# A change to a kernel

A Trainium2 kernel in Tile. Each change is traced through the code before it is run; then its result is given, and at the end why.

## The reference

~~~python
import numpy as np
def setup_inputs():
    batch, seq_len, d_model = (16, 2048, 256)
    return {'w': np.random.randn(d_model).astype(np.float32) * 0.1, 'u': np.random.randn(d_model).astype(np.float32), 'k': np.random.randn(batch, seq_len, d_model).astype(np.float32), 'v': np.random.randn(batch, seq_len, d_model).astype(np.float32)}
def reference(w: np.ndarray, u: np.ndarray, k: np.ndarray, v: np.ndarray) -> np.ndarray:
    batch, seq_len, d_model = k.shape
    output = np.zeros_like(v)
    for b in range(batch):
        aa = np.zeros(d_model, dtype=np.float32)
        bb = np.zeros(d_model, dtype=np.float32)
        pp = np.full(d_model, -1e+38, dtype=np.float32)
        for t in range(seq_len):
            kk = k[b, t, :].copy()
            vv = v[b, t, :].copy()
            ww = u + kk
            qq = np.maximum(pp, ww)
            e1 = np.exp(pp - qq)
            e2 = np.exp(ww - qq)
            output[b, t, :] = (e1 * aa + e2 * vv) / (e1 * bb + e2 + 1e-08)
            ww = pp - w + kk
            qq = np.maximum(ww, kk)
            e1 = np.exp(ww - qq)
            e2 = np.exp(kk - qq)
            aa = e1 * aa + e2 * vv
            bb = e1 * bb + e2
            pp = qq
    return output.astype(np.float32)
import numpy as _np_drawn
_drawn = setup_inputs
def setup_inputs():
    _np_drawn.random.seed(64133007)
    return _drawn()
~~~

## The kernel

This version passes the check below.

~~~python
from contextlib import ExitStack
import concourse.bass as bass
import concourse.tile as tile
from concourse import bass_utils, mybir
from concourse._compat import with_exitstack
F32 = mybir.dt.float32
F32R = mybir.dt.float32r
BF16 = mybir.dt.bfloat16
ALU = mybir.AluOpType
ACT = mybir.ActivationFunctionType
@with_exitstack
def kernel_body(
    ctx: ExitStack,
    tc: tile.TileContext,
    w: bass.AP,
    u: bass.AP,
    k: bass.AP,
    v: bass.AP,
    out: bass.AP,
):
    nc = tc.nc
    K = tc.keep_in_program_order
    PE, DVE, SC, POOL, SP = nc.tensor, nc.vector, nc.scalar, nc.gpsimd, nc.sync
    B, T, Dm = k.shape
    HS = 64
    TC = 2 * HS
    NST = T // TC
    D = 2 * Dm
    NP = 4 * NST
    RING = 12
    AHEAD = 6
    LAG = 9
    RS = 2.0 ** -20
    CAP = 54.0
    consts = ctx.enter_context(tc.tile_pool(name="consts", bufs=1))
    kpool = ctx.enter_context(tc.tile_pool(name="kpool", bufs=AHEAD))
    vpool = ctx.enter_context(tc.tile_pool(name="vpool", bufs=6))
    vbpool = ctx.enter_context(tc.tile_pool(name="vbpool", bufs=4))
    rpool = ctx.enter_context(tc.tile_pool(name="rpool", bufs=2))
    opool = ctx.enter_context(tc.tile_pool(name="opool", bufs=3))
    small = ctx.enter_context(tc.tile_pool(name="small", bufs=2))
    tiny = ctx.enter_context(tc.tile_pool(name="tiny", bufs=1))
    ps = ctx.enter_context(tc.tile_pool(name="ps", bufs=1, space=bass.MemoryType.PSUM))
    kr_of, vr_of, VB = {}, {}, {}
    def v_mode(n):
        return "dma" if n >= 9 and n % 4 == 2 else "dve"
    def load(n, kq=None, vq=None):
        c, p = divmod(n, 4)
        src = [x[4 * p:4 * p + 4, c * TC:(c + 1) * TC, :].rearrange("n t d -> t n d") for x in (k, v)]
        kr = kpool.tile([128, 4, Dm], F32, tag="kr", name="kr")
        K((kq or POOL).dma_start(out=kr, in_=src[0]))
        kr_of[n] = kr
        if v_mode(n) == "dma":
            vb = vbpool.tile([128, 4, Dm], BF16, tag="vb", name="vb")
            K(POOL.dma_start(out=vb, in_=src[1]))
            VB[n] = vb
        else:
            vr = vpool.tile([128, 4, Dm], F32, tag="vr", name="vr")
            K((vq or POOL).dma_start(out=vr, in_=src[1]))
            vr_of[n] = vr
    def matrix(name, dt):
        return consts.tile([128, 128], dt, tag=name, name=name)
    def fill(ap, value):
        K(DVE.memset(ap.bitcast(F32) if ap.dtype == F32R else ap, value))
    GE, NE = ALU.is_ge, ALU.not_equal
    def select(ap, cmp, fill, base, cm, pattern):
        K(POOL.affine_select(out=ap, in_=ap, pattern=pattern, compare_op=cmp,
                             fill=fill, base=base, channel_multiplier=cm))
    M1, I1, Lx, COf = [matrix(x, F32) for x in ("M1", "I1", "Lx", "COf")]
    wuf = consts.tile([128, 2, Dm], F32, tag="wuf", name="wuf")
    idle = consts.tile([128, D], BF16, tag="idle", name="idle")
    OH = consts.tile([128, 56], BF16, tag="OH", name="OH")
    Sel = consts.tile([128, 3, 2, 2, 4, 2], F32, tag="Sel", name="Sel")
    fill(M1, -1.0)
    fill(wuf, 0.0)
    load(0, SP, SP)
    for r, g0, x in ((0, 0, w), (1, 2, u)):
        K(SC.dma_start(out=wuf.rearrange("(g r) n d -> r g n d", r=32)[r, g0:4], in_=bass.AP(
            tensor=x.tensor, offset=x.offset, ap=[[0, 4 - g0], [0, 2], list(x.ap[0])])))
    K(SC.preload_act_table_set("natural_log_exp_and_others"))
    fill(I1, 0.0)
    fill(idle, 0.0)
    fill(Lx, 1.0)
    select(M1, GE, 0.0, -1, -1, [[1, 128]])
    select(I1, NE, 1.0, 0, -1, [[1, 128]])
    for q in range(2):
        K(POOL.iota(COf[64 * q:64 * q + 64, :], pattern=[[0, 2], [1, HS]], base=-HS // 2 - q, channel_multiplier=0,
                    allow_small_or_imprecise_dtypes=True))
    for g in (2, 3):
        select(COf, NE, 1.0, -32 * g - 1, 1, [[0, 128]])
    select(Lx, GE, 0.0, -1, -1, [[1, 128]])
    for h in range(2):
        select(Lx, NE, 1.0, -(HS * h + HS - 1), 1, [[0, 128]])
    for n in range(1, 3):
        load(n)
    NLE, NLZ, CO = matrix("NLE", F32R), matrix("NLZ", F32R), matrix("CO", F32R)
    K(DVE.tensor_scalar(NLE, M1, 0.5, None, ALU.add))
    for h in range(2):
        fill(NLE[HS * h:HS * h + HS, HS * (1 - h):HS * (2 - h)], 0.0)
    K(DVE.tensor_tensor(NLZ, NLE, I1, ALU.add))
    fill(Sel, 0.0)
    for j, r in ((0, 64), (1, 0), (2, 8)):
        for h in range(2):
            select(Sel[:, j, h], NE, 1.0, -r - h, 1, [[-16, 2], [-2, 4], [-32, 2]])
    for n in range(3, AHEAD):
        load(n)
    fill(OH, 0.0)
    for h in range(2):
        fill(OH[HS * h:HS * h + HS, 24 + h:25 + h], 1.0)
        fill(OH[HS * h:HS * h + 1, 32 + h:33 + h], 1.0)
    K(DVE.tensor_copy(CO, COf))
    for h in range(2):
        fill(Lx[HS * h:HS * h + HS, HS * (1 - h):HS * (2 - h)], 0.0)
    mats = {}
    for name, x, f in (("Id", I1, 1.0), ("IdN", I1, RS), ("L", Lx, 1.0), ("LN", Lx, RS)):
        mats[name] = matrix(name, BF16)
        K(DVE.tensor_single_scalar(mats[name], x, f, op=ALU.mult))
    mats["OH"], mats["Sel"] = OH, Sel.rearrange("p a h n c i -> p (a h) n (c i)")
    WU = consts.tile([128, D], F32R, tag="WU", name="WU")
    K(DVE.tensor_copy(WU, wuf.rearrange("p n d -> p (n d)")))
    EZR = consts.tile([128, 4, RING, 2, D], BF16, tag="EZR", name="EZR")
    KM = {}
    PS = ps.tile([128, 8, D], F32, tag="PS", name="PS")
    DENB, NUMB, MISC = PS[:, 4:6, :], PS[:, 6, :], PS[:, 7, :]
    TURNS = 9
    def half(n, z):
        j = (2 * n + z) % 3 if n < TURNS else z
        return PS[:, 2 * j:2 * j + 2, :]
    def ez(n):
        return EZR[:, :, n % RING]
    def round_k(n):
        km = consts.tile([128, 4, Dm], F32R, tag=f"km{n % 2}", name="km") if n < 2 else KM[n - 2]
        K(DVE.tensor_copy(km, kr_of.pop(n)))
        KM[n] = km
    def logs(n):
        km = KM[n].rearrange("p (i n) d -> p i (n d)", i=2)
        def rows(q):
            for i in range(2):
                g = 32 * (2 * q + i)
                K(PE.matmul(half(n, q)[:, i, :], CO[g:g + 32, :], WU[g:g + 32, :], start=True, stop=False,
                            tile_position=(g, 0), skip_group_check=True))
        def steps(q):
            for i in range(2):
                K(PE.matmul(half(n, q)[:, i, :], (NLE, NLZ)[q], km[:, i, :], start=False, stop=True,
                            skip_group_check=True))
        rows(0)
        rows(1)
        steps(0)
        steps(1)
    def exps(n):
        if n < TURNS:
            for q in range(2):
                K(SC.activation(ez(n)[:, q], half(n, q), ACT.Exp))
        else:
            K(SC.activation(ez(n)[:, 0:2], PS[:, 0:4, :].rearrange("p (q i) x -> p q i x", q=2), ACT.Exp))
    def cast_v(n):
        mode = v_mode(n)
        if mode == "dma":
            return
        vb = vbpool.tile([128, 4, Dm], BF16, tag="vb", name="vb")
        vr = vr_of.pop(n)
        if mode == "act":
            K(SC.activation(vb, vr, ACT.Copy))
        elif mode == "pool":
            K(POOL.tensor_copy(vb, vr))
        else:
            K(DVE.tensor_copy(vb, vr))
        VB[n] = vb
    def times_v(n):
        vb = VB.pop(n).rearrange("p (i n) d -> p i (n d)", i=2)
        K(DVE.tensor_mul(ez(n)[:, 2:4], ez(n)[:, 0:2], vb.unsqueeze(1).broadcast_to([128, 2, 2, D])))
    st = {}
    LL = consts.tile([128, 2, 2 * NST + 2, 32], F32, tag="LL", name="LL")
    A_of = [consts.tile([128, 8, 32], F32, tag=f"A{j}", name=f"A{j}") for j in range(2)]
    AB_of = [consts.tile([128, 2, 2, 32], F32, tag=f"AB{j}", name=f"AB{j}") for j in range(2)]
    CB_of = [consts.tile([128, 4, 128], BF16, tag=f"CB{j}", name=f"CB{j}") for j in range(2)]
    def state_start():
        for t in CB_of:
            K(DVE.memset(t, 0.0))
        K(DVE.memset(LL[:, 1, 1:2, :], 0.0))
        K(DVE.memset(A_of[1][:, 5:6, :], 100.0))
        K(DVE.memset(AB_of[0][:, :, 0, :], 0.0))
    def sums(n):
        c, p = divmod(n, 4)
        t = MISC[:, 0:Dm]
        for o in range(2):
            x = 24 - 16 * o - 2 * p
            for j in range(4):
                q, i = divmod(j, 2)
                K(PE.matmul(t[32 * j:32 * j + 32, :], mats["OH"][:, x:x + 32],
                            ez(n)[:, 2 * q, i, Dm * o:Dm * o + Dm],
                            start=p == 0 and o == 0, stop=p == 3 and o == 1,
                            tile_position=(0, 32 * j), skip_group_check=True))
    def copy_sums(c):
        ts = tiny.tile([128, Dm], F32, tag="ts", name="ts")
        if c == NST - 1:
            K(DVE.tensor_copy(ts, MISC[:, 0:Dm]))
        else:
            K(SC.activation(ts, MISC[:, 0:Dm], ACT.Copy))
        st[c, "ts"] = ts
    def turn(c):
        TS = MISC[:, Dm:Dm + 192].rearrange("p (a n e m) -> p a n e m", a=6, n=2, e=2)
        ts = st.pop((c, "ts"))
        for e in range(2):
            K(PE.matmul(TS[:, :, :, e, :], ts[:, 128 * e:128 * e + 128], mats["Sel"], start=True, stop=True,
                        skip_group_check=True))
        st[c, "TS"] = TS.rearrange("p a n e m -> p a (n e m)")
    def state_logs(c):
        K(SC.activation(LL[:, :, 2 * c + 2:2 * c + 4, :],
                        st[c, "TS"][:, 2:6, :].rearrange("p (a h) x -> p a h x", a=2), ACT.Ln))
    def state_offsets(c):
        A, last = A_of[c % 2], A_of[(c + 1) % 2]
        nF = tiny.tile([128, 2, 32], F32, tag="nF", name="nF")
        K(DVE.scalar_tensor_tensor(nF, LL[:, 1, 2 * c + 1:2 * c + 3, :], -1.0, LL[:, 1, 2 * c + 2:2 * c + 4, :],
                                   ALU.mult, ALU.subtract))
        for h in range(2):
            K(DVE.tensor_add(A[:, 6 + h, :], last[:, 5, :] if h == 0 else A[:, 4, :], nF[:, h, :]))
            K(DVE.scalar_tensor_tensor(A[:, 4 + h, :], LL[:, 0, 2 * c + 2 + h, :], -1.0, A[:, 6 + h, :],
                                       ALU.mult, ALU.min))
        K(DVE.tensor_sub(A[:, 0:2, :], A[:, 4:6, :], A[:, 6:8, :]))
        K(DVE.tensor_scalar(A[:, 2:4, :], A[:, 6:8, :], -1.0, CAP, ALU.mult, ALU.min))
    def state_weights(c):
        G = tiny.tile([128, 6, 32], F32, tag="G", name="G")
        K(SC.activation(G, A_of[c % 2][:, 0:6, :], ACT.Exp))
        st[c, "G"] = G
    def state_chain(c):
        G, TS = st[c, "G"], st.pop((c, "TS"))
        AB = AB_of[c % 2]
        tb = tiny.tile([128, 2, 2, 32], F32, tag="tb", name="tb")
        x = tiny.tile([128, 2, 32], F32, tag="x", name="x")
        K(DVE.tensor_mul(x, AB[:, :, 0, :], G[:, 0, :].unsqueeze(1).broadcast_to([128, 2, 32])))
        K(DVE.tensor_mul(tb, TS[:, 0:4, :].rearrange("p (a h) x -> p a h x", a=2),
                         G[:, 4:6, :].unsqueeze(1).broadcast_to([128, 2, 2, 32])))
        K(DVE.tensor_add(AB[:, :, 1, :], x, tb[:, :, 0, :]))
        CB = CB_of[c % 2]
        K(DVE.tensor_mul(bass.AP(tensor=CB.tensor, offset=CB.offset, ap=[list(CB.ap[0]), [64, 2], [32, 2], [129, 4], [4, 8]]),
                         AB.rearrange("p a h (b m) -> p a h b m", b=4),
                         G[:, 2:4, :].rearrange("p h (b m) -> p h b m", b=4).unsqueeze(1).broadcast_to([128, 2, 2, 4, 8])))
        st[c, "tb"] = tb
    def state_next(c):
        G, tb = st.pop((c, "G")), st.pop((c, "tb"))
        AB, nxt = AB_of[c % 2], AB_of[(c + 1) % 2]
        y = tiny.tile([128, 2, 32], F32, tag="y", name="y")
        K(DVE.tensor_mul(y, AB[:, :, 1, :], G[:, 1, :].unsqueeze(1).broadcast_to([128, 2, 32])))
        K(DVE.tensor_add(nxt[:, :, 0, :], y, tb[:, :, 1, :]))
    def turn_back(c):
        t = MISC[:, Dm:Dm + 128]
        for b in range(4):
            K(PE.matmul(t, CB_of[c % 2][:, b, :], mats["Id"], start=b == 0 and c == NST - 1, stop=b == 3,
                        skip_group_check=True))
        st[c, "CT"] = t
    def inject(c):
        cb = small.tile([128, 128], BF16, tag="cb", name="cb")
        K(DVE.tensor_copy(cb, st.pop((c, "CT"))))
        r0 = 4 * c % RING
        for q in range(2):
            for h in range(2):
                r, x = HS * h + HS - 1, 32 * (2 * q + h)
                K(SP.dma_start(
                    out=EZR[r:r + 1, 2 * (1 - q), r0:r0 + 4, :, :].rearrange("o p i (b x) -> o (p i b) x", b=4),
                    in_=cb[x:x + 32, :]))
    RD, OT = {}, {}
    def den(n):
        for m, q in (("L", 0), ("Id", 1)):
            for i in range(2):
                K(PE.matmul(DENB[:, i, :], mats[m], ez(n)[:, q, i, :], start=q == 0, stop=q == 1,
                            skip_group_check=True))
    def recip(n, between=lambda: None):
        rd = rpool.tile([128, 2, D], F32, tag="rd", name="rd")
        for i in (slice(0, 1), slice(1, 2)) if n == NP - 1 else (slice(0, 2),):
            K(SC.activation(rd[:, i, :], DENB[:, i, :], ACT.Ln, scale=RS))
            between()
            K(SC.activation(rd[:, i, :], rd[:, i, :], ACT.Exp, scale=-1.0))
        RD[n] = rd
    def num(n, bank, i):
        for m, q in (("LN", 2), ("IdN", 3)):
            K(PE.matmul(bank, mats[m], ez(n)[:, q, i, :], start=q == 2, stop=q == 3, skip_group_check=True))
    def mult(n, bank, i):
        if n not in OT:
            OT[n] = opool.tile([128, 4, Dm], F32, tag="ot", name="ot")
        o, rd = OT[n].rearrange("p (i n) d -> p i (n d)", i=2), RD[n]
        K(DVE.tensor_mul(o[:, i, :], bank, rd[:, i, :]))
    def store(n):
        c, p = divmod(n, 4)
        RD.pop(n)
        K(POOL.dma_start(out=out[4 * p:4 * p + 4, c * TC:(c + 1) * TC, :].rearrange("n t d -> t n d"),
                         in_=OT.pop(n)))
    def last_outputs(n, H):
        c, p = divmod(n, 4)
        for i in range(2):
            mult(n, H[:, i, :], i)
            for j, eng in ((0, SP), (1, SC)):
                b = 4 * p + 2 * i + j
                K(eng.dma_start(out=out[b, c * TC:(c + 1) * TC, :], in_=OT[n][:, 2 * i + j, :]))
    later = {}
    for c in range(NST):
        s = 4 * c + 3
        plan = [(s + 1, "act", copy_sums), (s + 1, "pe", turn),
                (s + 2, "act", state_logs), (s + 2, "chain", state_offsets),
                (s + 3, "act", state_weights), (s + 3, "chain", state_chain),
                (s + 4, "nums", turn_back), (s + 4, "mid", inject), (s + 4, "chain", state_next)]
        if c == NST - 1:
            plan = [(s, "last", copy_sums), (s + 1, "nums", turn),
                    (s + 1, "recip", state_logs), (s + 1, "mid", state_offsets),
                    (s + 2, "recip", state_weights), (s + 2, "mid", state_chain),
                    (s + 2, "pe", turn_back), (s + 2, "last", inject)]
        for slot, where, f in plan:
            later.setdefault((slot, where), []).append((f, c))
    def small_work(n, where):
        for f, c in later.pop((n, where), []):
            f(c)
    for _ in range(14):
        K(PE.matmul(MISC, idle[:, 0:128], idle, start=True, stop=True, skip_group_check=True))
    round_k(0)
    logs(0)
    cast_v(0)
    round_k(1)
    state_start()
    for n in range(NP + LAG + 2):
        q, qp = n - LAG, n - LAG - 1
        live, out_q, out_qp = n < NP, 0 <= q < NP, 0 <= qp < NP
        if n + AHEAD < NP:
            load(n + AHEAD)
        drain = n > NP
        if drain and out_qp:
            H = PS[:, 2 * (n % 2):2 * (n % 2) + 2, :]
            for i in range(2):
                num(qp, H[:, i, :], i)
        elif out_qp:
            num(qp, NUMB, 0)
        if q > 0 and out_q:
            den(q)
        if 0 < n < NP:
            sums(n - 1)
        small_work(n, "nums")
        if live:
            exps(n)
        small_work(n, "act")
        if q > 0 and out_q:
            recip(q, lambda: small_work(n, "recip"))
        if qp == NP - 1:
            last_outputs(qp, H)
        elif drain and out_qp:
            small_work(n, "mid")
            mult(qp, H, slice(0, 2))
            store(qp)
        elif out_qp:
            mult(qp, NUMB, 0)
        small_work(n, "mid")
        if n + 2 < NP:
            round_k(n + 2)
        if n + 1 < NP:
            cast_v(n + 1)
        if out_qp and not drain:
            num(qp, NUMB, 1)
            mult(qp, NUMB, 1)
            store(qp)
        small_work(n, "chain")
        if live:
            times_v(n)
        if n + 1 < NP:
            logs(n + 1)
        if q == 0:
            den(q)
            recip(q)
        if n == NP - 1:
            sums(n)
        small_work(n, "pe")
        small_work(n, "last")
    assert not later
_INS = ['w', 'u', 'k', 'v']
_OUTS = [((16, 2048, 256), 'float32')]
def kernel(**inputs):
    import numpy as _np
    import concourse.bacc as _bacc
    import concourse.tile as _tile
    from concourse import mybir as _mybir
    from concourse.bass_utils import run_bass_kernel_spmd as _run
    nc = _bacc.Bacc("TRN2", target_bir_lowering=False, num_devices=1)
    arrays, args = {}, []
    for name in _INS:
        a = _np.ascontiguousarray(inputs[name])
        if a.dtype.kind in "iu":
            a = a.astype(_np.int64)
        arrays[f"in_{name}_dram"] = a
        args.append(nc.dram_tensor(f"in_{name}_dram", a.shape, _mybir.dt.from_np(a.dtype), kind="ExternalInput").ap())
    for i, (shape, dtype) in enumerate(_OUTS):
        dt = _mybir.dt.from_np(_np.dtype(dtype))
        args.append(nc.dram_tensor(f"out_{i}_dram", shape, dt, kind="ExternalOutput").ap())
    with _tile.TileContext(nc) as tc:
        kernel_body(tc, *args)
    r = _run(nc, [arrays], core_ids=[0])
    got = tuple(r.results[0][f"out_{i}_dram"] for i in range(len(_OUTS)))
    return got[0]
~~~

## The check

Each version is built for the chip and then run in the instruction-level simulator with its race detector on. The run must end, and the outputs must be finite and agree with the reference within bounds. A version can fail by a data race, a semaphore race, a deadlock, NaN or inf, wrong values, a read of memory that it has not written, or a refusal by the build. The simulator fills memory that was never written with NaN and refuses most reads of bytes that still belong to an earlier tile. Tile gives a tile its slot at its first write; tiles of one tag take their slots in the order in which the code first writes them, while other ready work may be reordered; a deadlock over slots is found when the kernel is built.

## Change 1, to the kernel above

~~~diff
--- before.py
+++ after.py
@@ -68,12 +68,14 @@
                              fill=fill, base=base, channel_multiplier=cm))
     M1, I1, Lx, COf = [matrix(x, F32) for x in ("M1", "I1", "Lx", "COf")]
     wuf = consts.tile([128, 2, Dm], F32, tag="wuf", name="wuf")
-    idle = consts.tile([128, D], BF16, tag="idle", name="idle")
+    CB_of = [consts.tile([128, 4, 128], BF16, tag=f"CB{j}", name=f"CB{j}") for j in range(2)]
+    idle = CB_of[1].rearrange("p b x -> p (b x)")
     OH = consts.tile([128, 56], BF16, tag="OH", name="OH")
     Sel = consts.tile([128, 3, 2, 2, 4, 2], F32, tag="Sel", name="Sel")
     fill(M1, -1.0)
     fill(wuf, 0.0)
-    load(0, SP, SP)
+    for n in range(3):
+        load(n, SP, SP)
     for r, g0, x in ((0, 0, w), (1, 2, u)):
         K(SC.dma_start(out=wuf.rearrange("(g r) n d -> r g n d", r=32)[r, g0:4], in_=bass.AP(
             tensor=x.tensor, offset=x.offset, ap=[[0, 4 - g0], [0, 2], list(x.ap[0])])))
@@ -91,7 +93,7 @@
     select(Lx, GE, 0.0, -1, -1, [[1, 128]])
     for h in range(2):
         select(Lx, NE, 1.0, -(HS * h + HS - 1), 1, [[0, 128]])
-    for n in range(1, 3):
+    for n in range(3, AHEAD):
         load(n)
     NLE, NLZ, CO = matrix("NLE", F32R), matrix("NLZ", F32R), matrix("CO", F32R)
     K(DVE.tensor_scalar(NLE, M1, 0.5, None, ALU.add))
@@ -99,11 +101,9 @@
         fill(NLE[HS * h:HS * h + HS, HS * (1 - h):HS * (2 - h)], 0.0)
     K(DVE.tensor_tensor(NLZ, NLE, I1, ALU.add))
     fill(Sel, 0.0)
-    for j, r in ((0, 64), (1, 0), (2, 8)):
+    for j, r in ((0, 0), (1, 8), (2, 64)):
         for h in range(2):
             select(Sel[:, j, h], NE, 1.0, -r - h, 1, [[-16, 2], [-2, 4], [-32, 2]])
-    for n in range(3, AHEAD):
-        load(n)
     fill(OH, 0.0)
     for h in range(2):
         fill(OH[HS * h:HS * h + HS, 24 + h:25 + h], 1.0)
@@ -173,10 +173,8 @@
     LL = consts.tile([128, 2, 2 * NST + 2, 32], F32, tag="LL", name="LL")
     A_of = [consts.tile([128, 8, 32], F32, tag=f"A{j}", name=f"A{j}") for j in range(2)]
     AB_of = [consts.tile([128, 2, 2, 32], F32, tag=f"AB{j}", name=f"AB{j}") for j in range(2)]
-    CB_of = [consts.tile([128, 4, 128], BF16, tag=f"CB{j}", name=f"CB{j}") for j in range(2)]
     def state_start():
-        for t in CB_of:
-            K(DVE.memset(t, 0.0))
+        fill(CB_of[0], 0.0)
         K(DVE.memset(LL[:, 1, 1:2, :], 0.0))
         K(DVE.memset(A_of[1][:, 5:6, :], 100.0))
         K(DVE.memset(AB_of[0][:, :, 0, :], 0.0))
@@ -207,7 +205,7 @@
         st[c, "TS"] = TS.rearrange("p a n e m -> p a (n e m)")
     def state_logs(c):
         K(SC.activation(LL[:, :, 2 * c + 2:2 * c + 4, :],
-                        st[c, "TS"][:, 2:6, :].rearrange("p (a h) x -> p a h x", a=2), ACT.Ln))
+                        st[c, "TS"][:, 0:4, :].rearrange("p (a h) x -> p a h x", a=2), ACT.Ln))
     def state_offsets(c):
         A, last = A_of[c % 2], A_of[(c + 1) % 2]
         nF = tiny.tile([128, 2, 32], F32, tag="nF", name="nF")
@@ -229,7 +227,7 @@
         tb = tiny.tile([128, 2, 2, 32], F32, tag="tb", name="tb")
         x = tiny.tile([128, 2, 32], F32, tag="x", name="x")
         K(DVE.tensor_mul(x, AB[:, :, 0, :], G[:, 0, :].unsqueeze(1).broadcast_to([128, 2, 32])))
-        K(DVE.tensor_mul(tb, TS[:, 0:4, :].rearrange("p (a h) x -> p a h x", a=2),
+        K(DVE.tensor_mul(tb, TS.rearrange("p (a h) x -> p a h x", a=3)[:, 0:3:2],
                          G[:, 4:6, :].unsqueeze(1).broadcast_to([128, 2, 2, 32])))
         K(DVE.tensor_add(AB[:, :, 1, :], x, tb[:, :, 0, :]))
         CB = CB_of[c % 2]
@@ -254,11 +252,10 @@
         K(DVE.tensor_copy(cb, st.pop((c, "CT"))))
         r0 = 4 * c % RING
         for q in range(2):
-            for h in range(2):
-                r, x = HS * h + HS - 1, 32 * (2 * q + h)
-                K(SP.dma_start(
-                    out=EZR[r:r + 1, 2 * (1 - q), r0:r0 + 4, :, :].rearrange("o p i (b x) -> o (p i b) x", b=4),
-                    in_=cb[x:x + 32, :]))
+            row = EZR[HS - 1:128:HS, 2 * q, r0, 0, 0:1]
+            K(SP.dma_start(
+                out=bass.AP(tensor=row.tensor, offset=row.offset, ap=[list(row.ap[0]), [1, 4 * 2 * D]]),
+                in_=cb[HS * q:HS * q + HS, :]))
     RD, OT = {}, {}
     def den(n):
         for m, q in (("L", 0), ("Id", 1)):
@@ -300,7 +297,7 @@
                 (s + 3, "act", state_weights), (s + 3, "chain", state_chain),
                 (s + 4, "nums", turn_back), (s + 4, "mid", inject), (s + 4, "chain", state_next)]
         if c == NST - 1:
-            plan = [(s, "last", copy_sums), (s + 1, "nums", turn),
+            plan = [(s + 1, "copy", copy_sums), (s + 1, "turn", turn),
                     (s + 1, "recip", state_logs), (s + 1, "mid", state_offsets),
                     (s + 2, "recip", state_weights), (s + 2, "mid", state_chain),
                     (s + 2, "pe", turn_back), (s + 2, "last", inject)]
@@ -309,62 +306,87 @@
     def small_work(n, where):
         for f, c in later.pop((n, where), []):
             f(c)
-    for _ in range(14):
-        K(PE.matmul(MISC, idle[:, 0:128], idle, start=True, stop=True, skip_group_check=True))
+    def idle_matmuls(n, bank):
+        for _ in range(n):
+            K(PE.matmul(bank, idle[:, 0:128], idle, start=True, stop=True, skip_group_check=True))
+    idle_matmuls(16, MISC)
     round_k(0)
     logs(0)
     cast_v(0)
     round_k(1)
     state_start()
-    for n in range(NP + LAG + 2):
+    for n in range(LAG):
+        load(n + AHEAD)
+        exps(n)
+        logs(n + 1)
+        if n:
+            sums(n - 1)
+        small_work(n, "act")
+        small_work(n, "nums")
+        small_work(n, "pe")
+        idle_matmuls(4, NUMB)
+        small_work(n, "mid")
+        small_work(n, "chain")
+        times_v(n)
+        cast_v(n + 1)
+        round_k(n + 2)
+    for n in range(LAG, NP):
         q, qp = n - LAG, n - LAG - 1
-        live, out_q, out_qp = n < NP, 0 <= q < NP, 0 <= qp < NP
         if n + AHEAD < NP:
             load(n + AHEAD)
-        drain = n > NP
-        if drain and out_qp:
-            H = PS[:, 2 * (n % 2):2 * (n % 2) + 2, :]
-            for i in range(2):
-                num(qp, H[:, i, :], i)
-        elif out_qp:
+        first = n == LAG
+        if not first:
             num(qp, NUMB, 0)
-        if q > 0 and out_q:
             den(q)
-        if 0 < n < NP:
+        if n % 4 == 0:
             sums(n - 1)
         small_work(n, "nums")
-        if live:
-            exps(n)
+        exps(n)
         small_work(n, "act")
-        if q > 0 and out_q:
-            recip(q, lambda: small_work(n, "recip"))
-        if qp == NP - 1:
-            last_outputs(qp, H)
-        elif drain and out_qp:
-            small_work(n, "mid")
-            mult(qp, H, slice(0, 2))
-            store(qp)
-        elif out_qp:
+        if not first:
+            recip(q)
             mult(qp, NUMB, 0)
         small_work(n, "mid")
         if n + 2 < NP:
             round_k(n + 2)
         if n + 1 < NP:
             cast_v(n + 1)
-        if out_qp and not drain:
+        else:
+            times_v(n)
+        if not first:
             num(qp, NUMB, 1)
             mult(qp, NUMB, 1)
             store(qp)
         small_work(n, "chain")
-        if live:
+        if n + 1 < NP:
             times_v(n)
-        if n + 1 < NP:
             logs(n + 1)
-        if q == 0:
+        else:
+            den(q + 1)
+        if first:
             den(q)
             recip(q)
-        if n == NP - 1:
-            sums(n)
+        if n % 4:
+            sums(n - 1)
+        small_work(n, "pe")
+    sums(NP - 1)
+    small_work(NP, "copy")
+    for n in range(NP, NP + LAG + 1):
+        q, qp = n - LAG, n - LAG - 1
+        H = PS[:, 2 * (n % 2):2 * (n % 2) + 2, :]
+        for i in range(2):
+            num(qp, H[:, i, :], i)
+        small_work(n, "turn")
+        if q < NP:
+            recip(q, lambda: small_work(n, "recip"))
+        if q + 1 < NP:
+            den(q + 1)
+        if qp == NP - 1:
+            last_outputs(qp, H)
+        else:
+            mult(qp, H, slice(0, 2))
+            store(qp)
+        small_work(n, "mid")
         small_work(n, "pe")
         small_work(n, "last")
     assert not later
~~~

### Trace

1. The hunks in order.
 - `idle` becomes a flat view of `CB_of[1]`, and both `CB` tiles are allocated earlier.
 - Loads 0–2 go on SP, loads 3–5 move before the `Sel` selects.
 - `Sel` rows are reordered from (64, 0, 8) to (0, 8, 64).
 - `state_start` fills only `CB_of[0]`.
 - `state_logs` reads TS 0:4 and `state_chain` reads a stepped TS slice.
 - `inject` issues two DMAs instead of four, with a hand-built destination.
 - The final plan uses slots "copy" and "turn".
 - The main loop splits into n=0..8, 9..63 and 64..73. It adds idle matmuls into NUMB (bank 6), moves `sums`, and runs `den` one group ahead in the drain.

2. Is `idle` written before the PE reads it, and is CB_of[1] zero when the state uses it? `fill(idle, 0.0)` covers 4*128 = 512 = D columns, the whole tile. The last idle matmuls run at n=8. `state_chain(1)` first writes the diagonals at slot 7+3 = 10, and `turn_back(1)` reads at 11. The off-diagonals remain zero. CB_of[0] is filled in `state_start`, before `state_chain(0)` at n=6. Closed.

3. Does the `Sel` permutation match its readers? `sums` puts EZ sums on row 0+, first-row values on row 8+, and EZ*v sums on row 64+. TS index a=2j+h now gives 0:2 = row 0, 2:4 = row 8, 4:6 = row 64. The logs read 0:4, so LL[:,0] comes from row 0 and LL[:,1] from row 8, the same as the former 2:6 reading. `tb` takes j=0 and j=2 through `[:, 0:3:2]`, shape [128,2,2,32]. The halves of `tb` have changed places: index 0 is now the denominator and index 1 the numerator. Something downstream must change with it.

4. The downstream is AB, CB and `inject`. The G weights broadcast over that axis, and the AB zero fill covers both halves. CB places index a at column 64*a, so cb rows 0..63 are denominator and 64..127 numerator. Formerly q=0 went to channel 2; now `2 * q` sends rows 0..63 to channel 0 (EZ) and rows 64..127 to channel 2 (EZ*v). Consistent.

5. Does the new `inject` destination name the right bytes? `EZR[63:128:64, ...]` gives partitions 63 and 127, so dim 0 is [64 rows, 2]. The next dim is 4*2*512 = 4096 contiguous elements, exactly four ring slots of one channel. With r0 in {0,4,8}, the last run ends at slot 12 and stays in the channel. Count is 2*4096 = 8192 = 64*128. Source order is row 32h+(p,i,b), then x; h is outermost on both sides. The Trainium skill's DMA page takes partitions from dim 0 alone, and here only dim 0 steps partitions on both sides. The `wuf` DMAs already step 32 partitions in dim 0. The shapes [2,4096] and [64,128] differ; the former pair [1,32,128] and [32,128] also differed in rank, though only by a unit dim. This leaves a small doubt about a builder check that no printed line decides.

6. First loop, n=0: `exps(0)` reads banks 0–3, then `logs(1)` writes j=2 (banks 4,5) and j=0 (banks 0,1) from km1, rounded beforehand. `round_k(2)` then reuses km0, already read by `logs(0)`. n=8: `exps(8)` reads j=1,2, `logs(9)` writes j=0,1, `cast_v(9)` and `round_k(10)` follow. At n=9 `exps(9)`, `round_k(11)` and `cast_v(10)` (DMA mode) continue the sequence. No index is skipped.

7. Can the moved `sums` break PSUM accumulation in MISC? By the Trainium skill's PSUM page a start clears bits over the bank in the written quadrants. `turn(c)` starts at n=4c+4, after `sums(4c+3)`: in the first loop sums precede "pe", and in the second `n % 4 == 0` puts them early. The next group opens at n=4c+5. `turn_back(c)` runs without start at n=4c+7; the start in `sums(4c+4)` cleared its columns, so b=0 overwrites and b=1..3 add. For c=1: turn at 8, sums(8) at the end of 9, turn_back at 11, sums(10) later in 11, sums(11) early in 12. The group survives. Its TS readers ran at n=9 and 10, before the overwrite.

8. Is the copy taken before or after the group closes at the end? n=63 issues sums(62), then sums(63), then "copy" at 64, then "turn" at 64. `state_logs(15)` runs inside `recip(55)`, offsets at "mid", weights and chain at 65, then `turn_back(15)` with start=True and `inject(15)` in "last". Each reads what the previous wrote.

9. Does the earlier `den` in the drain outrun the injection or DENB's reader? n=63: recip(54) reads DENB, then den(55). n=64: recip(55), den(56). inject(14) was at n=63. den(60), the first needing inject(15), is issued at n=68, while inject(15) is at 65. den(63) is at 71, recip(63) at 72, and n=73 takes the `last_outputs` branch. In the second loop den(0) comes at n=9, two trips after inject(0).

10. Slots and ring. `exps(n)` overwrites slot n-12, whose last num was issued at n-2. rd: at n=64, rd54 and rd55 are live, two slots; `mult(54)` is the last reader of 54. vb: at n=4 the order is vb10, vb5; at n=8 vb14 comes with vb8 and vb10 live, then vb9: four slots suffice. kr6 reuses kr0, rounded before the loop. Each wait is on earlier code, so no cycle appears.

11. Banks and leftover work. NUMB gets zeros through n=8 with start=True and has no reader; num(0) at n=10 starts anew. H at n=64 is banks 0–1 after exps(63). Slots used by c=14 end at 63, and c=15's "copy", "turn", "recip", "mid", "pe" and "last" are all called, so `assert not later` holds.

12. No fault is found. The riskiest new access is the merged injection DMA together with the swapped halves; `2 * q` against `[64, 2]` in CB, and a destination run of exactly 4096 elements, close it. The remaining doubt is acceptance of unequal DMA shapes. The forecast is a pass.

Verdict before the run: it passes the check (chance of passing: 85 in 100).

### Result

The version passed the check. It also gave the right result on a Trainium2 chip.

## Why change 1 passed

A near version produced NaN or inf:

~~~text
NonfiniteError: dt.float32@PS_187_set+3840:[[4096, 128], [1, 128]]_acted has 4096 nonfinite elements, 25%
~~~

From that version to this one:

~~~diff
--- before.py
+++ after.py
@@ -253,7 +253,8 @@
         r0 = 4 * c % RING
         for q in range(2):
+            row = EZR[HS - 1:128:HS, 2 * q, r0, 0, 0:1]
             K(SP.dma_start(
-                out=EZR[HS - 1:128:HS, 2 * q, r0:r0 + 4, :, :].rearrange("h p i (b x) -> h (p i b) x", b=4),
-                in_=cb[HS * q:HS * q + HS, :].rearrange("(h m) x -> h m x", h=2)))
+                out=bass.AP(tensor=row.tensor, offset=row.offset, ap=[list(row.ap[0]), [1, 4 * 2 * D]]),
+                in_=cb[HS * q:HS * q + HS, :]))
     RD, OT = {}, {}
     def den(n):
@@ -318,8 +319,8 @@
         load(n + AHEAD)
         exps(n)
-        small_work(n, "act")
         logs(n + 1)
         if n:
             sums(n - 1)
+        small_work(n, "act")
         small_work(n, "nums")
         small_work(n, "pe")
~~~

The easiest place to break is the hand-off from `sums` to `copy_sums`. `plan` puts `copy_sums(c)` in "act" at slot 4c+4, and the group's last part, `sums(4c+3)`, is `sums(n - 1)` in that same trip. Tile keeps dependencies in code order, so a copy written first reads an incomplete group without any race.

In the first loop the passing version writes `if n: sums(n - 1)` above `small_work(n, "act")`, which covers n=4 and n=8. In the second, `if n % 4 == 0` puts it ahead of "act". At the end, `sums(NP - 1)` precedes `small_work(NP, "copy")`.

The near version ran "act" first. At n=4 only `sums(0)` to `sums(2)` had been issued. Their `OH` windows put zeros in the rows of p=3, so `turn` carried zeros into TS and `state_logs` took `Ln` of 0.

The message agrees: offset 3840 is 7*512+256, that is `MISC[:, Dm:]`. Its 128 columns are `TS[:, 0:4, :]`, and 4096 of 16384 elements is 25%, one p of four. The operation reported is the `Ln` in `state_logs`, one trip after the copy; that it was chunk 0's, copied at n=4 and read at n=5, is likely. The decisive rule comes from the code: `later`'s slots and the zero columns of `OH`.

The trace in hindsight. Step 8 asks the deciding question, whether the copy follows the closed group, but answers it only for the last chunk. Step 7 orders "pe" and `turn` after `sums` and never places `copy_sums` in "act" at n=4 and n=8, where the near version broke. Step 12 named the injection DMA as the riskiest access instead. The result settles the doubt of step 5 over the [2,4096] and [64,128] shapes: the build accepted them, and the chip run gave the right result.

To carry over. When a loop is split and its calls are reordered, check for every deferred task, here `copy_sums` in "act", that the last matmul of the accumulation group it reads is written before it, in each of the new loops.
